# A change to a kernel

A Trainium2 kernel in raw Bass. Each change is traced through the code before it is run; then its result is given, and at the end why.

## The inputs

From the reference program:

~~~python
D_MODEL = 1024
BATCH = 1
SEQ = 256
DEPTH = 2
CTX_LEN = 256
GRID_W = 64
N_HEADS = 8
N_KV_HEADS = 2
HEAD_DIM = 64
ATTN_W = N_HEADS * HEAD_DIM
KV_W = N_KV_HEADS * HEAD_DIM
CONV_W = D_MODEL - ATTN_W
MIX_W = ATTN_W + CONV_W
IN_W = ATTN_W + 2 * KV_W + 2 * CONV_W
CONV_K = 31
D_FF = 2816
N_EXPERTS = 8
TOP_K = 2
Q_BLOCK = 128
ROPE_THETA = 10000.0
EPS = 1e-6
kernel_name = "hybrid_attn_conformer_moe_prefix_dit"
_drawn_inputs = setup_inputs
def setup_inputs(seed: int = 0) -> dict:
    key = jax.random.key(seed)
    ks = jax.random.split(key, 32)
    f32 = jnp.float32
    n_dense = (DEPTH + 1) // 2
    n_moe = DEPTH // 2
    def nrm(k, shape, scale):
        return jax.random.normal(k, shape, f32) * scale
    return dict(
        x=nrm(ks[0], (BATCH, SEQ, D_MODEL), 1.0),
        c=nrm(ks[1], (BATCH, D_MODEL), 1.0),
        ctx=nrm(ks[2], (BATCH, CTX_LEN, D_MODEL), 1.0),
        c_ctx=nrm(ks[3], (D_MODEL,), 1.0),
        w_ada=nrm(ks[4], (DEPTH, D_MODEL, 6 * D_MODEL), D_MODEL ** -0.5),
        b_ada=nrm(ks[5], (DEPTH, 6 * D_MODEL), 0.01),
        norm1_g=1.0 + nrm(ks[6], (DEPTH, D_MODEL), 0.01),
        w_in=nrm(ks[7], (DEPTH, D_MODEL, IN_W), D_MODEL ** -0.5),
        q_norm_g=1.0 + nrm(ks[8], (DEPTH, HEAD_DIM), 0.01),
        k_norm_g=1.0 + nrm(ks[9], (DEPTH, HEAD_DIM), 0.01),
        dw_w=nrm(ks[10], (DEPTH, CONV_K, CONV_W), CONV_K ** -0.5),
        dw_b=nrm(ks[11], (DEPTH, CONV_W), 0.01),
        conv_ln_g=1.0 + nrm(ks[12], (DEPTH, CONV_W), 0.01),
        conv_ln_b=nrm(ks[13], (DEPTH, CONV_W), 0.01),
        w_out=nrm(ks[14], (DEPTH, MIX_W, D_MODEL), MIX_W ** -0.5),
        norm2_g=1.0 + nrm(ks[15], (DEPTH, D_MODEL), 0.01),
        ffn_w1=nrm(ks[16], (n_dense, D_MODEL, D_FF), D_MODEL ** -0.5),
        ffn_w3=nrm(ks[17], (n_dense, D_MODEL, D_FF), D_MODEL ** -0.5),
        ffn_w2=nrm(ks[18], (n_dense, D_FF, D_MODEL), D_FF ** -0.5),
        router_w=nrm(ks[19], (n_moe, D_MODEL, N_EXPERTS), D_MODEL ** -0.5),
        router_b=nrm(ks[20], (n_moe, N_EXPERTS), 0.01),
        exp_w1=nrm(ks[21], (n_moe, N_EXPERTS, D_MODEL, D_FF), D_MODEL ** -0.5),
        exp_w3=nrm(ks[22], (n_moe, N_EXPERTS, D_MODEL, D_FF), D_MODEL ** -0.5),
        exp_w2=nrm(ks[23], (n_moe, N_EXPERTS, D_FF, D_MODEL), D_FF ** -0.5),
        final_g=1.0 + nrm(ks[24], (D_MODEL,), 0.01),
    )
def setup_inputs(seed=0):
    import zlib
    import numpy as np
    out = dict(_drawn_inputs(seed))
    spreads = {}
    factors = {'norm1_g': 8.0,
     'q_norm_g': 8.0,
     'k_norm_g': 8.0,
     'dw_b': 8.0,
     'conv_ln_g': 4.259,
     'conv_ln_b': 5.171,
     'router_b': 30.343,
     'final_g': 32.361,
     'norm2_g': 3.202}
    for name, (base, spread) in spreads.items():
        noise = np.random.default_rng([zlib.crc32(name.encode()), seed]).standard_normal(out[name].shape)
        drawn = base * np.exp(spread * noise) if base else spread * noise
        out[name] = __import__('jax').numpy.asarray(drawn.astype(out[name].dtype))
    for name, factor in factors.items():
        out[name] = (out[name] * factor).astype(out[name].dtype)
    return out
~~~

## The kernel

This version passes the check below. Parts that the changes do not touch are left out, as marked.

~~~python
from contextlib import ExitStack
import concourse.bass as bass
from concourse import mybir
ALU = mybir.AluOpType
ACT = mybir.ActivationFunctionType
F32 = mybir.dt.float32
F32R = mybir.dt.float32r
AX = mybir.AxisListType.X
P = 128
D = 1024
KT = D // P
S = 256
TT = 2 * S
HD = 64
NQ = 512
NC = 4
# ... lines 17 to 21 left out
NE = 8
EPS = 1e-6
BLOCK = 32
BLOCKS = 3
C = BLOCK * BLOCKS
# ... lines 27 to 31 left out
TAIL = OFF[4] + SLOT
RING = TAIL + 3 * D
# ... lines 34 to 43 left out
MOD_TURNS = [(0, 0), (0, 1), (0, 2), (1, 1), (1, 2), (1, 0)]
# ... lines 45 to 54 left out
CH = 3
WIDTH = [1024, 1024, 768]
NG = NE * CH
ROW_UNITS = [w // 256 for w in WIDTH]
SMALL = [1, 3, 5, 7]
LARGE = [i for i in range(NE) if i not in SMALL]
# ... lines 61 to 70 stand in the diff
def unit_numbers():
    h, y, n = {}, {}, 0
    for g in range(NG + 1):
        if g < NG:
# ... lines 75 to 83 left out
H_UNIT, Y_UNIT, UNITS = unit_numbers()
# ... lines 85 to 88 left out
def before(i, r, small, large):
    each = [small if p in SMALL else large for p in range(NE)]
    return r * sum(each) + sum(each[:i])
def before_group(g, r, small, large):
    return before(g // CH, r, CH * small, CH * large) + (g % CH) * (small if g // CH in SMALL else large)
CONSTS = ["ident", "mean_d", "mean_head", "mean_conv", "rot", "halves", "before", "ones"]
SEL = 8
# ... lines 96 to 105 left out
def backbone(nc, t, out):
    with ExitStack() as ctx:
        def sb(name, cols, rows=P):
            return ctx.enter_context(nc.sbuf_tensor(name, [rows, cols], F32))
        def sem(name):
            return ctx.enter_context(nc.semaphore(name))
        def view(name, cols, base, at):
            return nc.alloc_sbuf_tensor_at(name, [P, cols], F32R, offset=base + 4 * at)
# ... lines 114 to 116 left out
        tail_r = view("tail_halves", RING - TAIL, ring_base, TAIL)
        xT_base = nc.sbuf_base
        xT = sb("xT", KT * TT)
# ... lines 120 to 123 left out
        scr = sb("scratch", 8192)
        scr_r = view("scratch_halves", 8192, scr_base, 0)
        con_base = nc.sbuf_base
# ... lines 127 to 135 left out
        rw = sb("router_w", KT * NE)
# ... lines 137 to 149 left out
        bank = [ctx.enter_context(nc.psum_tensor(f"bank{i}", [P, 512], F32)) for i in range(8)]
        xv = xT[:, :].rearrange("p (c t) -> p c t", c=KT)
        hv = hT[:, :].rearrange("p (c t) -> p c t", c=KT)
# ... lines 153 to 156 left out
        ident = const("ident")
# ... lines 158 to 160 left out
        vtok = scr[:, 3072:3584].rearrange("p (n d) -> p n d", n=4)
        ypad = scr[:, 3584:3584 + 8 * (S + 2 * PAD)].rearrange("p (c s t) -> p c s t", c=NC, s=2)
        o = 3584 + 8 * (S + 2 * PAD)
        tmpA = [scr[:, o:o + 512], scr[:, o + 512:o + 1024]]
        rstd = scr[:, o + 1280:o + 1792]
        assert o + 1792 + 4 * P <= 8192
        acc = [ring[:, TAIL + i * 512:TAIL + (i + 1) * 512] for i in range(NC)]
# ... lines 168 to 177 stand in the diff
        rows_01, rows_2 = scr[:, 4096:4608], scr[:, 4608:5120]
        act_01, act_2 = scr[:, 5120:5632], scr[0:2 * BLOCK, 5632:6144]
        turned_at = [(scr[:, 6144:6656], scr[:, 6656:6912]), (held[:, 5376:5888], held[:, 5888:6144])]
# ... lines 181 to 189 stand in the diff
        def gathered_block(e, k, b):
            at = PLACE[e] * KT * C + k * C + b * BLOCK
            return held[:, at:at + BLOCK]
        def act_rows(b):
            return [act_01[0:HD, :], act_01[HD:P, :], act_2][b]
        def chunk_width(g):
            return WIDTH[g % CH] // 2
        def turned(g):
            return turned_at[g == NG - 1]
# ... lines 199 to 223 left out
        once = {n: sem(n) for n in ["norm_mm", "norm_inv", "norm_spread", "ks_mm", "ks_ready", "v_mm", "v_ready", "conv3", "mean_mm",
                                 "u_sig", "sc_mm", "nb_ready", "pv_mm", "mix_ready", "qk_norm", "qk_rot", "cd_ready", "cd_mm",
                                 "centred", "ln_sq", "ln_scaled", "key_inv", "key_spread"]}
        L = [{n: sem(f"{n}_{l}") for n in names} | once for l in range(2)]
        const_in, rest_in, rows_in, c_in, x_in, ctx_in, vec_in = (
            sem(n) for n in ["const_in", "rest_in", "rows_in", "c_in", "x_in", "ctx_in", "vec_in"])
        vec_mm, vec_ready, xt_mm, xt_even, xt_odd, silu_ready = (
            sem(n) for n in ["vec_mm", "vec_ready", "xt_mm", "xt_even", "xt_odd", "silu_ready"])
        f_mm, f_silu, a_ready, y_mm, x2 = sem("f_mm"), sem("f_silu"), sem("a_ready"), sem("y_mm"), sem("x2")
        hi_ready, lo_ready, y_part = sem("hi_ready"), sem("lo_ready"), sem("y_part")
        tok_mm, tok_ready, lg_mm, dm_ready, ed_ready, mask_ready, pos_mm, pos_ready = (
            sem(n) for n in ["tok_mm", "tok_ready", "lg_mm", "dm_ready", "ed_ready", "mask_ready",
# ... lines 236 to 243 stand in the diff
        row_kept, row_index, row_back, row_added = (
            sem(n) for n in ["row_kept", "row_index", "row_back", "row_added"])
        sqf, sumf, rootf, invf, outn, stored = (
            sem(n) for n in ["sqf", "sumf", "rootf", "invf", "outn", "stored"])
        mx_mm, mx_hi, mx_lo, hx_hi, hx_lo, h_ctx = (sem(n) for n in ["mx_mm", "mx_hi", "mx_lo", "hx_hi", "hx_lo", "h_ctx"])
        first_tap, q_root, q_inv, vT_ready = (
            sem(n) for n in ["first_tap", "q_root", "q_inv", "vT_ready"])
        norm_mm, norm_inv, norm_spread = once["norm_mm"], once["norm_inv"], once["norm_spread"]
        mod_mm, mod_row, mod_t, mod_done = sem("mod_mm"), sem("mod_row"), sem("mod_t"), sem("mod_done")
        filled = [sem(f"slot_filled_{s}") for s in range(SLOTS)]
        unit_in = [filled[s] if s < SLOTS and third == 0 else sem(f"unit_in_{s}_{third}") for s, third in RING_AT]
        dve_chain = sem("dve_chain")
        most_ready = sem("most_ready")
        eps_ready = sem("eps_ready")
# ... lines 258 to 260 left out
        def slot(n, k, w, at=0, halves=False):
# ... lines 262 to 321 left out
        last = {}
# ... lines 323 to 390 left out
        def query_column(pair):
            c, qt, _, sg = pair
            return 8 * c + 2 * (2 * sg + qt)
        def tap_order(l):
# ... lines 395 to 398 left out
            done, steps = [0] * NC, []
            before = {}
            for n, c in enumerate(order):
                steps.append((c, done[c] + 1, before.get(c)))
                before[c] = n + 1
                done[c] += 1
            assert done == ([0, TAPS - 4, TAPS - 1, TAPS - 1] if l else [TAPS - 1] * NC)
            return steps
        TAP_STEPS = [4 * (TAPS - 1), 3 * (TAPS - 1) - 3]
        DIAG_AT_TILE = 5
# ... lines 409 to 421 stand in the diff
            return r * sum(each) + sum(each[:i])
        pv = posm[:, 0:2 * NE].rearrange("p (e n) -> p e n", n=2)
        cv = comb[:, 0:2 * NE].rearrange("p (e n) -> p e n", n=2)
        placed, gate_last = (att[:, a:a + n].rearrange("p (e n) -> p e n", n=2) for a, n in ((16, 2 * NE), (32, 2)))
        of_position = scr[:, 7424:7488].rearrange("p (i e) -> p i e", e=NE)
        parts = scr[:, 7488:7616]
# ... lines 428 to 443 left out
        def _(sp):
# ... lines 445 to 457 left out
            def load(v, dst, src):
                if v >= UNITS_HELD:
                    sp.wait_ge(unit_done, v - UNITS_HELD + 1)
                elif v < 7:
                    sp.wait_ge(mx_mm, 2 * IN_TILES)
                else:
                    sp.wait_ge(L[1]["wo_mm"], 4 if v < 11 else KT)
                sp.dma_start(dst, src).then_inc(unit_in[v % UNITS_HELD], 16)
            def expert_weights(r):
# ... lines 467 to 469 left out
                def first(g):
# ... lines 471 to 501 left out
        def _(pe):
# ... lines 503 to 542 left out
            def modulate(l, b, n):
                turn = MOD_TURNS.index((l, b))
# ... lines 545 to 553 left out
            def turn_modulation(l, b):
                turn = MOD_TURNS.index((l, b))
# ... lines 556 to 573 left out
            for l in range(2):
# ... lines 575 to 731 left out
                U = pairs(l)
# ... lines 733 to 835 left out
                if l == 0:
# ... lines 837 to 884 left out
                    for d in range(KT):
                        norm_stat(L[1]["sq1"], hv, d, TT)
            pe.wait_ge(vec_in, 16 * 2)
            for k in range(KT):
                if k < 6:
# ... lines 890 to 896 stand in the diff
                    k = (b // 2) * 4 + c
# ... lines 898 to 906 stand in the diff
            pe.wait_ge(mask_ready, 1)
            mask = [small[:, 0:NE], small[:, NE:2 * NE]]
            mm(bank[5][:, 0:NE], const("before"), mask[0], start=True, stop=True)
            mm(bank[5][:, NE:2 * NE], const("before"), mask[1], start=True, stop=False)
            mm(bank[5][:, NE:2 * NE], const("ones"), mask[0], start=False, stop=True).then_inc(pos_mm, 1)
            mm(bank[4][:, 0:NE], const("ones"), mask[0], start=True, stop=False)
# ... lines 913 to 954 stand in the diff
            def scatter(n):
                for half in range(2):
# ... lines 957 to 962 stand in the diff
                    nq = chunk_width(g) // P
                    pe.wait_ge(a_tok, before_group(g, r, 2, 3) + 2)
                    for q in range(nq):
                        i = pe.transpose(s01[:, q * P:(q + 1) * P], act_01[:, q * P:(q + 1) * P], ident)
                    i.then_inc(a_mm, 1)
                    if g // CH not in SMALL:
                        pe.wait_ge(a_tok, before_group(g, r, 2, 3) + 3)
# ... lines 970 to 972 left out
                def pair(g, p):
                    e = g // CH
                    cw = chunk_width(g)
# ... lines 976 to 979 left out
                    for kk in range(2):
                        k = 2 * p + kk
                        for b in BLOCK_ORDER[e]:
                            ps = sums(g, b)
                            last = b == BLOCK_ORDER[e][-1]
                            for job in range(4):
                                w = w1 if (job < 2) == (b == 1) else w3
                                a = job % 2
                                i = mm(ps[BLOCK * job:BLOCK * (job + 1), 0:cw], gathered_block(e, k, b),
                                       w[:, kk, a * cw:(a + 1) * cw], start=(k == 0), stop=(k == KT - 1))
                                if kk == 1 and last and a == 1:
# ... lines 991 to 1041 stand in the diff
                    for p in range(KT // 2):
                        if g == 0:
                            pe.wait_ge(gathered, fill_of(0, p + 1, r))
# ... lines 1045 to 1073 stand in the diff
            rounds(pe, experts, last_scatter)
        @block.gpsimd
        def _(pool):
# ... lines 1077 to 1085 left out
        def _(act):
# ... lines 1087 to 1106 left out
            def norm_root(number, T, done, ps=bank[4]):
                act.wait_ge(norm_mm, number)
                f(rstd[0:T // 4, 0:P], ps[0:T // 4, 0:P], ACT.Sqrt, bias=eps[0:T // 4, 0:1]).then_inc(done, 1)
            def root(dst, bank_, T, stat, n, done):
                act.wait_ge(stat, n)
                f(dst[:, 0:T], bank_[:, 0:T], ACT.Sqrt, bias=eps[:, 0:1]).then_inc(done, 1)
# ... lines 1113 to 1117 left out
            for c in range(0, KT, 2):
                act.wait_ge(xt_mm, c + 1)
                f(xv[:, c, :], bank[c][:, :], ACT.Copy).then_inc(xt_even, 1)
# ... lines 1121 to 1123 left out
            def modulation_rows(l, b):
                turn = MOD_TURNS.index((l, b))
# ... lines 1126 to 1200 left out
            for l in range(2):
# ... lines 1202 to 1318 left out
                U = pairs(l)
                act.wait_ge(m["roped"], 4)
                for st in range(len(U) + 3):
                    p = st - 3
                    if 0 <= p < len(U) and p % 2 == 1:
                        c, _, _, sg = U[p]
# ... lines 1325 to 1355 left out
                for c in range(NC):
# ... lines 1357 to 1361 left out
                    f(mix_hi[l][NC + c], hv[:, NC + c, 0:TQ], ACT.Copy).then_inc(hx_hi, 1)
# ... lines 1363 to 1366 left out
                for c in range(KT):
                    if l == 0 and c < 4:
                        mixer_halves(0, IN_TILES + 4 + c)
                    act.wait_ge(m["x1"], ns * (c + 1))
                    f(sq2[:, c, 0:TQ], xv[:, c, 0:TQ], ACT.Square).then_inc(m["sq2"], 1)
# ... lines 1372 to 1382 left out
                if l == 0:
# ... lines 1384 to 1394 left out
                    for n in range(2, NF):
                        second_halves(n)
                        if n in (19, 20):
                            mixer_halves(1, 2 * n - 38)
                            mixer_halves(1, 2 * n - 37)
# ... lines 1400 to 1409 stand in the diff
                if r:
                    act.wait_ge(row_back, 64 * r)
                for z, (rows_, b, n) in enumerate([(rows_01, 0, HD), (rows_2, 2, BLOCK)][:BLOCKS_OF[e] - 1]):
                    act.wait_ge(yt_ready, before(e, r, 1, 2) + z + 1)
                    for half in range(2):
                        at = first_row(e) + b * BLOCK
# ... lines 1416 to 1431 stand in the diff
                    act.wait_ge(a_mm, before_group(g, r, 1, 2))
                    for n, b in enumerate(BLOCK_ORDER[e]):
                        if n < BLOCKS_OF[e] - 1:
                            act.wait_ge(h_done, before_group(g, r, 1, 2) + n + 1)
                        else:
                            act.wait_ge(unit_done, UNITS * r + H_UNIT[g, KT // 2 - 1, 1] + 1)
                        part = slice(0, HD) if b == 1 else slice(HD, P)
                        f(act_rows(b)[:, 0:cw], sums(g, b)[part, 0:cw], ACT.Silu).then_inc(a_silu, 1)
                def first_turned(g):
                    cw = chunk_width(g)
                    act.wait_ge(a_mm, before_group(g, r, 1, 2) + 1)
                    f(turned(g)[0][:, 0:cw], sums(g, 0)[:, 0:cw], ACT.Copy).then_inc(a_t01, 1)
                def rows_shifted(e):
                    act.wait_ge(unit_done, UNITS * r + Y_UNIT[CH * e + CH - 1, ROW_UNITS[CH - 1] - 1] + 1)
                    if (NE - 1) * r + e:
                        act.wait_ge(row_kept, kept_before(e, r))
                    for half in range(2):
                        f(rows_2[HD * half:HD * half + BLOCK, :],
                          bank[7][HD * half + BLOCK:HD * half + HD, :], ACT.Copy).then_inc(y_shift, 1)
                if r:
# ... lines 1452 to 1458 stand in the diff
                        rows_shifted(e - 1)
                    if g:
                        first_turned(g - 1)
                    if e and j == 1:
# ... lines 1463 to 1469 stand in the diff
                    gated(g)
                first_turned(NG - 1)
            def last_rows(r, last):
                if last:
                    act.wait_ge(gather_mm, FILLS * (r + 1))
                    act.dma_start(final_b, t["final_g"].rearrange("(a d) -> a d", a=1).to_broadcast([P, D])
# ... lines 1476 to 1483 left out
                    for n in range(2):
                        act.wait_ge(sumf, n + 1)
                        f(att[:, 6 + n:7 + n], att[:, 4 + n:5 + n], ACT.Sqrt, bias=eps[:, 0:1],
                          scale=1 / D).then_inc(rootf, 1)
            rounds(act, experts, last_rows)
        @block.vector
        def _(dve):
# ... lines 1491 to 1500 left out
            for c in range(1, KT, 2):
                dve.wait_ge(xt_mm, c + 1)
                dve.tensor_copy(xv[:, c, :], bank[c][:, :]).then_inc(xt_odd, 1)
# ... lines 1504 to 1508 left out
            def scale(c, T, done):
                tt(hv[:, c, 0:T], xv[:, c, 0:T], bank[5][:, 0:T], ALU.mult).then_inc(done, 1)
            def residual(ps, l, c, gate, sg, done):
                x = xv[:, c, sg * S:(sg + 1) * S]
                stt(out=x, in0=ps[:, sg * S:(sg + 1) * S], scalar=mods[l][:, gate + c, sg:sg + 1],
                    in1=x, op0=ALU.mult, op1=ALU.add).then_inc(done, 1)
# ... lines 1515 to 1531 left out
            def modulation(l, b):
                turn = MOD_TURNS.index((l, b))
# ... lines 1534 to 1536 left out
                ps = bank[7][:, :].rearrange("p (m q) -> p m q", q=32)[:, :, 0:2]
# ... lines 1538 to 1547 left out
            for l in range(2):
# ... lines 1549 to 1679 left out
                U = pairs(l)
                for st in range(len(U) + 1):
# ... lines 1682 to 1707 left out
                    if st:
                        n = TT - U[st - 1][2] * P
                        for hh in range(2):
# ... lines 1711 to 1713 left out
                            pr = prob[2 * ((st - 1) % 2) + hh][:, 0:n]
# ... lines 1715 to 1742 left out
                for c in range(KT + 2):
# ... lines 1744 to 1754 left out
                    if l == 0 and c >= 2:
                        dve.wait_ge(hi_ready, h_count(c - 2))
                        tt(h_lo[c - 2], hv[:, c - 2, :], h_hi[c - 2].bitcast(F32), ALU.subtract).then_inc(lo_ready, 1)
# ... lines 1758 to 1789 left out
            lg, r1, s1, lg2, r2, s2, t1 = (rt[:, 16 * i:16 * i + 16].rearrange("p (n e) -> p n e", n=2)
                                           for i in range(7))
            m1, q1, m2, q2, dm, ed, den, g1, g2 = (per_token(i) for i in range(9))
# ... lines 1793 to 1798 stand in the diff
            link(tt(r1, lg, spread(m1), ALU.is_equal))
            link(tt(r1, r1, rev, ALU.mult))
            link(dve.reduce_max(q1, r1, AX))
# ... lines 1802 to 1806 left out
            link(dve.reduce_max(q2, r2, AX))
            link(tt(s2, r2, spread(q2), ALU.is_equal))
            tt(masks, s1, s2, ALU.add).then_inc(mask_ready, 1)
# ... lines 1810 to 1821 stand in the diff
            def gates():
                dve.wait_ge(ed_ready, 1)
                link(ts(den, ed, 1.0, None, ALU.add))
# ... lines 1825 to 1833 left out
            def counted():
                dve.wait_ge(pos_mm, 2)
                dve.tensor_copy(held_by, bank[4][:, 0:NE]).then_inc(pos_ready, 1)
# ... lines 1837 to 1844 left out
            def ranked():
                dve.wait_ge(pos_ready, 2)
# ... lines 1847 to 1859 left out
                ts(most[:, :], den[:, 0:1], float(C), None, ALU.add).then_inc(most_ready, 1)
            def places_of_experts():
                link(by_expert(slots_by, con[:, CAP:CAP + NE]))
                link(by_expert(line_by, con[:, LINE:LINE + NE]))
                for n in range(2):
                    last = parts[:, 0:NE]
                    link(tt(last, of_position[:, NE - 1, :], cv[:, :, n], ALU.mult))
                    link(dve.reduce_sum(gate_last[:, 0, n:n + 1], last, AX))
            def rows_scaled(e, r):
                dve.wait_ge(unit_done, UNITS * r + Y_UNIT[CH * e + CH - 1, ROW_UNITS[CH - 1] - 1] + 1)
# ... lines 1870 to 1874 left out
                if e not in SMALL:
# ... lines 1876 to 1880 left out
                    i.then_inc(yt_ready, 1)
# ... lines 1882 to 1907 left out
            def choice_added(r, i):
# ... lines 1909 to 1912 left out
                else:
                    dve.wait_ge(row_copied, 5)
# ... lines 1915 to 1919 left out
            def add(r, i_):
# ... lines 1921 to 1923 left out
                dst = ftok[:, n, half, :]
                stt(out=dst, in0=bank[SCATTER_BANK[i_]][:, :], scalar=gate_last[:, 0, n:n + 1], in1=dst,
                    op0=ALU.mult, op1=ALU.add).then_inc(scatter_added, 1)
            def experts(r):
                def iota(i, n):
# ... lines 1929 to 1942 stand in the diff
                    i.then_inc(sel_ready, 1)
                def select_last():
                    if r:
                        dve.wait_ge(gather_mm, FILLS * r)
                    for n in range(2):
                        to = sel_last[n].rearrange("p (c t) -> p c t", t=HD)
                        slots_ = iota(NE - 1, HD).rearrange("p (c t) -> p c t", c=1).to_broadcast([P, 2, HD])
                        i = ts(to, slots_, placed[:, NE - 1, n:n + 1], None, ALU.is_equal)
                    i.then_inc(sel_ready, 1)
                def gated(g):
                    cw = chunk_width(g)
                    for n, b in enumerate(BLOCK_ORDER[g // CH]):
                        dve.wait_ge(a_silu, before_group(g, r, 2, 3) + n + 1)
                        part = slice(HD, P) if b == 1 else slice(0, HD)
                        dst = act_rows(b)[:, 0:cw]
                        tt(dst, dst, sums(g, b)[part, 0:cw], ALU.mult).then_inc(a_tok, 1)
                def second_turned(g):
                    cw = chunk_width(g)
# ... lines 1961 to 1980 stand in the diff
                for g in range(NG):
                    e, j = divmod(g, CH)
                    if e and j == 1:
# ... lines 1984 to 1991 stand in the diff
                        select_last()
                    elif g == NG - 1:
# ... lines 1994 to 1996 left out
            def last_rows(r, last):
# ... lines 1998 to 2023 left out
def tables():
# ... lines 2025 to 2041 left out
    cols = [np.asarray(i[:, None] % 32 == np.arange(SEL)[None, :], np.float32)]
# ... lines 2043 to 2046 left out
    for row in (np.where(np.arange(NE) == 0, -4096, np.arange(NE)), RANK_OF_POSITION,
                [slots(i) for i in range(NE)], [first_row(i) for i in range(NE)]):
        cols.append(np.broadcast_to(np.asarray(row, np.float32), (P, NE)))
    return np.ascontiguousarray(np.concatenate(cols, axis=1), dtype=np.float32)
# ... lines 2051 to 2068 left out
~~~

## The check

Each version is built for the chip and then run in the instruction-level simulator with its race detector on. The run must end, and the outputs must be finite and agree with the reference within bounds. A version can fail by a data race, a semaphore race, a deadlock, NaN or inf, wrong values, a read of memory that it has not written, or a refusal by the build. The simulator fills memory that was never written with NaN and refuses most reads of bytes that still belong to an earlier tile.

## Change 1, to the kernel above

~~~diff
--- before.py
+++ after.py
@@ -61,10 +61,14 @@
 RANK_OF_POSITION = [0] + [1 + (SMALL + LARGE[1:]).index(i) for i in range(1, NE)]
 BLOCKS_OF = [2 if i in SMALL else BLOCKS for i in range(NE)]
 BLOCK_ORDER = [[1, 0] if i in SMALL else [0, 1, 2] for i in range(NE)]
-SELECTS = 4
 PLACE = [3, 4, 5, 6, 1, 2, 3, 0]
-GATHERS = [(0,), (1, 2, 3), (7, 4, 5, 6)]
-FILLS = 4 + KT + KT + 1
+GATHERS = [(0,), (1,), (2, 3), (7, 4, 5, 6)]
+FILL_ROWS = [2, 2, 2, 1]
+FILL_STEPS = [None, [(1, 0), (1, 1), (2, 0), (2, 1)], [(4, 0), (4, 1), (5, 0), (5, 1)],
+              [(g, p) for g in (10, 11) for p in range(4)]]
+FIRST_FILL = [0, 4, 8, 12]
+FILLS = 21
+SELECTS = len(GATHERS) + 1
 def unit_at(v):
     s, third = RING_AT[v % UNITS_HELD]
     return OFF[0] + s * SLOT + third * UNIT
@@ -168,10 +172,8 @@
         tmpB = [ring[:, TAIL + 2048 + i * 512:TAIL + 2560 + i * 512] for i in range(2)]
         aT = [scr[:, i * 512:(i + 1) * 512] for i in range(16)] + \
              [ring[:, TAIL + i * 512:TAIL + (i + 1) * 512] for i in range(6)]
-        rest_c = view("row_rest_constants", 512, con_base, SEL + P)
-        h2_hi = scr_r[:, 0:2048].rearrange("p (n d) -> p n d", n=2)
-        h2_lo = [[tail_r[:, 2048:2560], tail_r[:, 2560:3072]], [scr_r[:, 7680:8192], rest_c[:, :]]]
-        lgT = scr[0:NE, 4096:4096 + S]
+        h2_rows = scr[:, 0:2048].rearrange("p (n d) -> p n d", n=2)
+        lgT = [scr[0:NE, 4096 + n * P:4096 + (n + 1) * P] for n in range(2)]
         ftok = scr[:, 2048:4096].rearrange("p (n h d) -> p n h d", n=2, h=2)
         final_b = ring[:, TAIL + 2048:TAIL + 3072]
         held = nc.alloc_sbuf_tensor_at("gathered", [P, 3 * 2048], F32, offset=xT_base + 4 * 2048)
@@ -181,9 +183,9 @@
         gate_b = scr[:, 6912:7424]
         chosen = [held[:, 768 + i * D:768 + (i + 1) * D] for i in range(4)]
         to_token = held[:, 4864:5120].rearrange("p (n t) -> p n t", n=2)
-        xT_r = view("xT_halves", KT * TT, xT_base, 0)
-        sel_first = [xT_r[:, n * TT + S:n * TT + S + C] for n in range(2)]
-        sel_later = [xT_r[:, (2 + n) * TT:(2 + n) * TT + 4 * C] for n in range(2)]
+        sel_at = [[xT[:, n * TT + S:n * TT + S + C] for n in range(2)],
+                  [xT[:, (2 + n) * TT + S:(2 + n) * TT + S + C] for n in range(2)]] + \
+                 [[xT[:, (2 + n) * TT:(2 + n) * TT + C * len(m)] for n in range(2)] for m in GATHERS[2:]]
         sel_last = [xT[:, n * TT:n * TT + P] for n in range(2)]
         def unit(v, n):
             return ring[:, unit_at(v):unit_at(v) + 2 * n].rearrange("p (k n) -> p k n", k=2)
@@ -236,8 +238,8 @@
                              "pos_mm", "pos_ready"])
         h2_late, gate_ready, final_in, lg_ready = sem("h2_late"), sem("gate_ready"), sem("final_in"), sem("lg_ready")
         unit_done, h_done = sem("unit_done"), sem("h_done")
-        sel_ready, tok_rest, gather_mm, gathered, row_mm, row_copied = (
-            sem(n) for n in ["sel_ready", "tok_rest", "gather_mm", "gathered", "row_mm", "row_copied"])
+        sel_ready, gather_mm, gathered, row_mm, row_copied = (
+            sem(n) for n in ["sel_ready", "gather_mm", "gathered", "row_mm", "row_copied"])
         a_silu, a_tok, a_mm, a_t01, a_t2 = (sem(n) for n in ["a_silu", "a_tok", "a_mm", "a_t01", "a_t2"])
         y_shift, yt_ready, scatter_mm, scatter_added = (
             sem(n) for n in ["y_shift", "yt_ready", "scatter_mm", "scatter_added"])
@@ -409,13 +411,14 @@
         DIAG_AT_HEAD = [4, 4, 3, 2, 1, 0, 0]
         segs = [[0, 1], [0]]
         def fill_of(turn, i, r):
-            return FILLS * r + [0, 4, 4 + KT][turn] + i
+            return FILLS * r + FIRST_FILL[turn] + i
         def fills_at(g, spot):
-            e, j = divmod(g, CH)
-            return [(e // 2 + 1, 4 * (j - 1) + spot)] if e in (0, 2) and j else []
+            return [(turn, FILL_STEPS[turn].index((g, spot))) for turn in (1, 2, 3) if (g, spot) in FILL_STEPS[turn]]
         def fill_sums(g, spot):
             return sums(g - 1, 2 - spot % 2)
         FIRST_FILL_BANK = [7, 6, 5, 3]
+        ROW_STEP = CH
+        ROW_BANK = [5, 2, 5, 2, 5]
         SCATTER_BANK = [0, 1, 2, 5]
         def kept_before(i, r):
             each = [32 if p in SMALL else 64 for p in range(NE - 1)]
@@ -890,7 +893,9 @@
                     pe.wait_ge(L[1]["h2_ready"], k + 1)
                 else:
                     pe.wait_ge(h2_late, k - 5)
-                i = mm(bank[4][0:NE, 0:S], rw[:, k * NE:(k + 1) * NE], hv[:, k, 0:S], start=(k == 0), stop=(k == KT - 1))
+                for n in range(2):
+                    i = mm(bank[4][32 * n:32 * n + NE, 0:P], rw[:, k * NE:(k + 1) * NE], hv[:, k, n * P:(n + 1) * P],
+                           start=(k == 0), stop=(k == KT - 1))
             i.then_inc(lg_mm, 1)
             def rows_turned(b):
                 for c in range(4):
@@ -898,9 +903,9 @@
                     i = pe.transpose(bank[b][:, c * P:(c + 1) * P], hv[:, k, (b % 2) * P:(b % 2 + 1) * P], ident)
                 i.then_inc(tok_mm, 1)
             rows_turned(0)
-            pe.wait_ge(lg_ready, 1)
+            pe.wait_ge(lg_ready, 2)
             for n in range(2):
-                i = pe.transpose(bank[6][:, n * NE:(n + 1) * NE], lgT[:, n * P:(n + 1) * P], ident[0:NE, 0:NE])
+                i = pe.transpose(bank[6][:, n * NE:(n + 1) * NE], lgT[n], ident[0:NE, 0:NE])
             i.then_inc(lg_mm, 1)
             for b in range(1, 4):
                 rows_turned(b)
@@ -913,42 +918,30 @@
             mm(bank[4][:, 0:NE], const("ones"), mask[1], start=False, stop=True).then_inc(pos_mm, 1)
             def landed_unit(v):
                 pe.wait_ge(unit_in[v % UNITS_HELD], unit_base[v % UNITS_HELD] + 16 * (v // UNITS_HELD + 1))
-            def gather_first(r, i_):
-                pe.wait_ge(sel_ready, SELECTS * r + 1)
-                if r == 0:
-                    pe.wait_ge(tok_ready, 2 if i_ < 2 else 4)
-                    pe.wait_ge(tok_rest, 2 if i_ < 2 else 4)
-                ps = bank[FIRST_FILL_BANK[i_]]
-                for c in range(2):
-                    k = 2 * i_ + c
-                    for v in range(2):
-                        for n in range(2):
-                            rows_ = h2_lo[n][k // 4][:, (k % 4) * P:(k % 4 + 1) * P] if v else h2_hi[:, n, k * P:(k + 1) * P]
-                            i = mm(ps[:, c * C:(c + 1) * C], rows_, sel_first[n],
-                                   start=(v == 0 and n == 0), stop=(v == 1 and n == 1))
-                i.then_inc(gather_mm, 1)
-            def gather_later(r, turn, k, ps):
+            def gather(r, turn, i_, ps):
                 pe.wait_ge(sel_ready, SELECTS * r + turn + 1)
-                for v in range(2):
+                cols = C * len(GATHERS[turn])
+                for c in range(FILL_ROWS[turn]):
+                    k = FILL_ROWS[turn] * i_ + c
+                    if r + turn == 0:
+                        pe.wait_ge(tok_ready, 2 if k < KT // 2 else 4)
                     for n in range(2):
-                        rows_ = h2_lo[n][k // 4][:, (k % 4) * P:(k % 4 + 1) * P] if v else h2_hi[:, n, k * P:(k + 1) * P]
-                        cols = C * len(GATHERS[turn])
-                        i = mm(ps[:, 0:cols], rows_, sel_later[n][:, 0:cols],
-                               start=(v == 0 and n == 0), stop=(v == 1 and n == 1))
+                        i = mm(ps[:, c * cols:(c + 1) * cols], h2_rows[:, n, k * P:(k + 1) * P], sel_at[turn][n],
+                               start=(n == 0), stop=(n == 1))
                 i.then_inc(gather_mm, 1)
             def residual_rows(pr):
                 half, n = divmod(pr, 2)
                 for c in range(4):
-                    i = pe.transpose(bank[4 + pr][:, c * P:(c + 1) * P], xv[:, 4 * half + c, n * P:(n + 1) * P], ident)
+                    i = pe.transpose(bank[ROW_BANK[pr + 1]][:, c * P:(c + 1) * P], xv[:, 4 * half + c, n * P:(n + 1) * P], ident)
                 i.then_inc(row_mm, 1)
             def gate_rows():
                 for half in range(2):
                     for c in range(4):
-                        i = mm(bank[3][HD * half:HD * half + HD, c * P:(c + 1) * P],
+                        i = mm(bank[ROW_BANK[0]][HD * half:HD * half + HD, c * P:(c + 1) * P],
                                mods[1][:, 40 + 4 * half + c, 0:1].to_broadcast([P, HD]), ident, start=True, stop=True)
                 i.then_inc(row_mm, 1)
             def slots_of_tokens(r, ps):
-                pe.wait_ge(sel_ready, SELECTS * r + 4)
+                pe.wait_ge(sel_ready, SELECTS * (r + 1))
                 for n in range(2):
                     i = pe.transpose(ps[:, n * P:(n + 1) * P], sel_last[n], ident)
                 i.then_inc(gather_mm, 1)
@@ -957,6 +950,39 @@
                     part = slice(HD * half, HD * half + HD)
                     mm(bank[SCATTER_BANK[2 * n + half]][:, :], to_token[part, n, :], rows_01[part, :],
                        start=True, stop=True).then_inc(scatter_mm, 1)
+            def second_unit(r, g, u):
+                e, j = divmod(g, CH)
+                cw = chunk_width(g)
+                at01, at2 = turned(g)
+                v = UNITS * r + Y_UNIT[g, u]
+                w2 = unit(v, D)
+                if u == 0:
+                    pe.wait_ge(a_t01, NG * r + g + 1)
+                    if e not in SMALL:
+                        pe.wait_ge(a_t2, before_group(g, r, 0, 1) + 1)
+                    if j == 0 and NE * r + e:
+                        pe.wait_ge(yt_ready, before(e, r, 1, 2))
+                landed_unit(v)
+                first, last = j == 0 and u == 0, j == CH - 1 and u == ROW_UNITS[j] - 1
+                def at(tile):
+                    return divmod(tile, cw // P)
+                for i_ in range(2):
+                    a, q = at(2 * u + i_)
+                    for half in range(2):
+                        for b in range(2):
+                            c0 = q * P + b * HD + a * BLOCK
+                            quarter = slice((2 * half + b) * BLOCK, (2 * half + b + 1) * BLOCK)
+                            i = mm(bank[6][quarter, :], at01[:, c0:c0 + BLOCK], w2[:, i_, half * 512:(half + 1) * 512],
+                                   start=(first and i_ == 0), stop=(last and i_ == 1))
+                    if i_ == 0 and e not in SMALL:
+                        for half in range(2):
+                            for i2 in range(2):
+                                a2, q2 = at(2 * u + i2)
+                                c0 = q2 * HD + a2 * BLOCK
+                                quarter = slice((2 * half + i2) * BLOCK, (2 * half + i2 + 1) * BLOCK)
+                                mm(bank[7][quarter, :], at2[:, c0:c0 + BLOCK], w2[:, i2, half * 512:(half + 1) * 512],
+                                   start=first, stop=last)
+                i.then_inc(unit_done, 1)
             def experts(r):
                 def turn(g):
                     s01, s2 = sums(g, 0), sums(g, 1)
@@ -991,51 +1017,20 @@
                                     i.then_inc(unit_done, 1)
                             if k == KT - 1 and not last:
                                 i.then_inc(h_done, 1)
-                def second_unit(g, u):
-                    e, j = divmod(g, CH)
-                    cw = chunk_width(g)
-                    at01, at2 = turned(g)
-                    v = UNITS * r + Y_UNIT[g, u]
-                    w2 = unit(v, D)
-                    if u == 0:
-                        pe.wait_ge(a_t01, NG * r + g + 1)
-                        if e not in SMALL:
-                            pe.wait_ge(a_t2, before_group(g, r, 0, 1) + 1)
-                        if j == 0 and NE * r + e:
-                            pe.wait_ge(yt_ready, before(e, r, 1, 2))
-                    landed_unit(v)
-                    first, last = j == 0 and u == 0, j == CH - 1 and u == ROW_UNITS[j] - 1
-                    def at(tile):
-                        return divmod(tile, cw // P)
-                    for i_ in range(2):
-                        a, q = at(2 * u + i_)
-                        for half in range(2):
-                            for b in range(2):
-                                c0 = q * P + b * HD + a * BLOCK
-                                quarter = slice((2 * half + b) * BLOCK, (2 * half + b + 1) * BLOCK)
-                                i = mm(bank[6][quarter, :], at01[:, c0:c0 + BLOCK], w2[:, i_, half * 512:(half + 1) * 512],
-                                       start=(first and i_ == 0), stop=(last and i_ == 1))
-                        if i_ == 0 and e not in SMALL:
-                            for half in range(2):
-                                for i2 in range(2):
-                                    a2, q2 = at(2 * u + i2)
-                                    c0 = q2 * HD + a2 * BLOCK
-                                    quarter = slice((2 * half + i2) * BLOCK, (2 * half + i2 + 1) * BLOCK)
-                                    mm(bank[7][quarter, :], at2[:, c0:c0 + BLOCK], w2[:, i2, half * 512:(half + 1) * 512],
-                                       start=first, stop=last)
-                    i.then_inc(unit_done, 1)
                 if r:
                     pe.wait_ge(yt_ready, before(0, r, 1, 2))
                     pe.wait_ge(scatter_added, 4 * r)
                 for i_ in range(4):
-                    gather_first(r, i_)
+                    gather(r, 0, i_, bank[FIRST_FILL_BANK[i_]])
                 for g in range(NG):
                     e, j = divmod(g, CH)
-                    if e in (0, 2) and j == 2:
-                        pe.wait_ge(gathered, fill_of(e // 2 + 1, 4, r))
-                    if e in (1, 3) and j == 0:
-                        pe.wait_ge(gathered, fill_of(e // 2 + 1, KT, r))
+                    for turn_ in (1, 2, 3):
+                        if g in [step + 1 for step, _ in FILL_STEPS[turn_]]:
+                            done = [step < g for step, _ in FILL_STEPS[turn_]].count(True)
+                            pe.wait_ge(gathered, fill_of(turn_, done, r))
                     if g == 1 and r == 0:
+                        pe.wait_ge(pos_ready, 2)
+                    if g == ROW_STEP + 1 and r == 0:
                         pe.wait_ge(row_copied, 5)
                     if g == NG - 1:
                         pe.wait_ge(gathered, FILLS * (r + 1))
@@ -1045,29 +1040,29 @@
                         pair(g, p)
                         if g and p == 0:
                             turn(g - 1)
-                        if g + r == 0 and p == 1:
-                            pe.wait_ge(L[1]["x1"], KT)
-                            pe.wait_ge(gathered, 4)
-                            pe.wait_ge(pos_ready, 2)
-                            for pr in range(4):
-                                residual_rows(pr)
-                            gate_rows()
+                        if g == ROW_STEP and r == 0:
+                            if p == 0:
+                                pe.wait_ge(L[1]["x1"], KT)
+                                gate_rows()
+                            else:
+                                pe.wait_ge(row_copied, p)
+                            residual_rows(p)
                         for turn_, k in fills_at(g, p):
                             if p == 1 and (g - 1) // CH not in SMALL:
                                 pe.wait_ge(a_t2, before_group(g - 1, r, 0, 1) + 1)
                             if p >= 2:
                                 pe.wait_ge(gathered, fill_of(turn_, k - 1, r))
-                            gather_later(r, turn_, k, fill_sums(g, p))
+                            gather(r, turn_, k, fill_sums(g, p))
                         if g == NG - 2 and p == 2:
                             slots_of_tokens(r, sums(g - 1, 2))
                     if g:
                         for u in range(ROW_UNITS[(g - 1) % CH]):
                             if g == NG - 1 and u == 2:
                                 turn(g)
-                            second_unit(g - 1, u)
+                            second_unit(r, g - 1, u)
+            def last_scatter(r, last):
                 for u in range(ROW_UNITS[CH - 1]):
-                    second_unit(NG - 1, u)
-            def last_scatter(r, last):
+                    second_unit(r, NG - 1, u)
                 pe.wait_ge(yt_ready, before(0, r + 1, 1, 2))
                 for n in range(2):
                     scatter(n)
@@ -1400,10 +1395,10 @@
                         if n == 21:
                             mixer_halves(1, 4)
             act.wait_ge(lg_mm, 1)
-            f(lgT, bank[4][0:NE, 0:S], ACT.Copy).then_inc(lg_ready, 1)
+            f(lgT[1], bank[4][32:32 + NE, 0:P], ACT.Copy).then_inc(lg_ready, 1)
             for b in range(4):
                 act.wait_ge(tok_mm, b + 1)
-                f(h2_hi[:, b % 2, (b // 2) * 512:(b // 2 + 1) * 512], bank[b][:, :], ACT.Copy).then_inc(tok_ready, 1)
+                f(h2_rows[:, b % 2, (b // 2) * 512:(b // 2 + 1) * 512], bank[b][:, :], ACT.Copy).then_inc(tok_ready, 1)
             act.wait_ge(dm_ready, 1)
             f(rt[:, 122:124], rt[:, 120:122], ACT.Exp).then_inc(ed_ready, 1)
             def rows_kept_of(e, r):
@@ -1416,16 +1411,13 @@
                         act.dma_start(rows_kept[at:at + n, half * 512:(half + 1) * 512],
                                       rows_[HD * half:HD * half + n, :]).then_inc(row_kept, 16)
             def experts(r):
-                def gathered_first(i_):
-                    act.wait_ge(gather_mm, fill_of(0, i_ + 1, r))
-                    at = (PLACE[0] * KT + 2 * i_) * C
-                    f(held[:, at:at + 2 * C], bank[FIRST_FILL_BANK[i_]][:, 0:2 * C], ACT.Copy).then_inc(gathered, 1)
-                def gathered_later(turn, k, ps):
-                    act.wait_ge(gather_mm, fill_of(turn, k + 1, r))
+                def gathered_rows(turn, i_, ps):
+                    act.wait_ge(gather_mm, fill_of(turn, i_ + 1, r))
+                    m, ks = len(GATHERS[turn]), FILL_ROWS[turn]
                     at = PLACE[GATHERS[turn][0]] * KT * C
-                    n = len(GATHERS[turn])
-                    to = held[:, at:at + n * KT * C].rearrange("p (b k t) -> p b k t", b=n, k=KT)
-                    f(to[:, :, k, :], ps[:, 0:n * C].rearrange("p (b t) -> p b t", b=n), ACT.Copy).then_inc(gathered, 1)
+                    to = held[:, at:at + m * KT * C].rearrange("p (b k t) -> p k b t", b=m, k=KT)
+                    f(to[:, ks * i_:ks * i_ + ks, :, :], ps[:, 0:ks * m * C].rearrange("p (k b t) -> p k b t", k=ks, b=m),
+                      ACT.Copy).then_inc(gathered, 1)
                 def gated(g):
                     cw = chunk_width(g)
                     e = g // CH
@@ -1452,7 +1444,7 @@
                     act.wait_ge(row_added, 4 * r)
                     act.wait_ge(scatter_mm, 4 * r)
                 for i_ in range(4):
-                    gathered_first(i_)
+                    gathered_rows(0, i_, bank[FIRST_FILL_BANK[i_]])
                 for g in range(NG):
                     e, j = divmod(g, CH)
                     if e and j == 1 and e - 1 not in SMALL:
@@ -1463,7 +1455,7 @@
                         rows_kept_of(e - 1, r)
                     for p in range(KT // 2):
                         for turn_, k in fills_at(g, p):
-                            gathered_later(turn_, k, fill_sums(g, p))
+                            gathered_rows(turn_, k, fill_sums(g, p))
                     if g == NG - 2:
                         act.wait_ge(gather_mm, FILLS * (r + 1))
                         f(held[:, 4864:5120], sums(g - 1, 2)[:, 0:2 * P], ACT.Copy).then_inc(gathered, 1)
@@ -1793,6 +1785,8 @@
             rev = both(con[:, REV:REV + NE])
             masks = small[:, 0:2 * NE].rearrange("p (n e) -> p n e", n=2)
             counts = bank[5][:, 0:2 * NE].rearrange("p (n e) -> p n e", n=2)
+            dve.wait_ge(lg_mm, 1)
+            dve.tensor_copy(lgT[0], bank[4][0:NE, 0:P]).then_inc(lg_ready, 1)
             dve.wait_ge(lg_mm, 2)
             link(tt(lg, bank[6][:, 0:2 * NE].rearrange("p (n e) -> p n e", n=2), both(rb[:, :]), ALU.add))
             link(dve.reduce_max(m1, lg, AX))
@@ -1810,12 +1804,6 @@
             tt(dm, m2, m1, ALU.subtract).then_inc(dm_ready, 1)
             dve.wait_ge(mask_ready, 1)
             link(ts(lg2, masks, -BIG, BIG, ALU.mult, ALU.add))
-            def rows_rest_of(b):
-                dve.wait_ge(tok_ready, b + 1)
-                n, half = b % 2, b // 2
-                tt(h2_lo[n][half], bank[b][:, :], h2_hi[:, n, half * 512:(half + 1) * 512].bitcast(F32),
-                   ALU.subtract).then_inc(tok_rest, 1)
-            rows_rest_of(0)
             dve.wait_ge(pos_mm, 1)
             tt(pv.rearrange("p e n -> p n e"), counts, lg2, ALU.add).then_inc(pos_ready, 1)
             dve.wait_ge(pos_ready, 1)
@@ -1929,14 +1917,16 @@
                     at = IOTA + r * slots(i)
                     return con[:, at:at + n]
                 def select(turn):
-                    if turn == 0 and r:
-                        dve.wait_ge(gather_mm, fill_of(0, 4, r - 1))
-                    elif turn == 1:
-                        dve.wait_ge(*((gather_mm, fill_of(2, KT, r - 1)) if r else (row_mm, 4)))
+                    if turn < 2 and r:
+                        dve.wait_ge(gather_mm, fill_of(3, KT, r - 1))
                     elif turn == 2:
-                        dve.wait_ge(gather_mm, fill_of(1, KT, r))
+                        dve.wait_ge(gather_mm, fill_of(1, 4, r))
+                        if r == 0:
+                            dve.wait_ge(row_mm, 5)
+                    elif turn == 3:
+                        dve.wait_ge(gather_mm, fill_of(2, 4, r))
                     for n in range(2):
-                        to = (sel_later if turn else sel_first)[n]
+                        to = sel_at[turn][n]
                         for i_, e in enumerate(GATHERS[turn]):
                             at = (placed if turn else pv)[:, e, n:n + 1]
                             i = ts(to[:, i_ * C:(i_ + 1) * C], iota(e, C), at, None, ALU.is_equal)
@@ -1961,20 +1951,17 @@
                     dve.wait_ge(a_mm, before_group(g, r, 1, 2) + 2)
                     dve.tensor_copy(turned(g)[1][:, 0:cw // 2], sums(g, 1)[:, 0:cw // 2]).then_inc(a_t2, 1)
                 def rows_copied():
+                    dve.wait_ge(row_mm, 1)
+                    dve.tensor_copy(gate_b, bank[ROW_BANK[0]][:, :]).then_inc(row_copied, 1)
                     for pr in range(4):
                         half, n = divmod(pr, 2)
-                        dve.wait_ge(row_mm, pr + 1)
-                        dve.tensor_copy(ftok[:, n, half, :], bank[4 + pr][:, :]).then_inc(row_copied, 1)
-                    dve.wait_ge(row_mm, 5)
-                    dve.tensor_copy(gate_b, bank[3][:, :]).then_inc(row_copied, 1)
+                        dve.wait_ge(row_mm, pr + 2)
+                        dve.tensor_copy(ftok[:, n, half, :], bank[ROW_BANK[pr + 1]][:, :]).then_inc(row_copied, 1)
                 select(0)
                 if r == 0:
-                    for b in range(1, 4):
-                        rows_rest_of(b)
                     counted()
                     gates()
                     ranked()
-                    rows_copied()
                 select(1)
                 if r == 0:
                     places_of_experts()
@@ -1984,8 +1971,12 @@
                         rows_scaled(e - 1, r)
                     if g and (g - 1) // CH not in SMALL:
                         second_turned(g - 1)
-                    if g == 5:
+                    if g == ROW_STEP:
+                        if r == 0:
+                            rows_copied()
                         select(2)
+                    elif g == 7:
+                        select(3)
                     elif g == 8:
                         rows_found(r)
                     elif g == 16:
~~~

### Trace

1. The hunks in order.
- Tables: `GATHERS` has four turns, `FILL_ROWS=[2,2,2,1]`, `FIRST_FILL=[0,4,8,12]`, `FILLS=21`, `SELECTS=5`.
- Views: `h2_hi`/`h2_lo` become fp32 `h2_rows` (scr 0:2048); `lgT` becomes two pieces; `sel_at` replaces `sel_first`/`sel_later` in xT.
- Semaphores: `tok_rest` goes.
- `fill_of`, `fills_at`, `ROW_STEP=3`, `ROW_BANK=[5,2,5,2,5]`.
- PE: router sums split over bank 4 partitions 0:8 and 32:40; `lg_ready` waits 2; one `gather`; row transposes move to g=3; `second_unit` is hoisted, and its last uses move into `last_scatter`.
- ACT: copies `lgT[1]`; one `gathered_rows`.
- DVE: copies `lgT[0]`; `rows_rest_of` goes; new `select` waits; `rows_copied` moves to g=3; `select(3)` at g=7.

2. Router logits. Do two interleaved groups in bank 4 clear each other's bits? Outputs start at partitions 0 and 32, each 8 rows. The Trainium skill's PSUM page limits a first matmul's clearing to the bank and the 32-partition quadrants written, so k=1..7 accumulate properly. ACT reads 32:40 while DVE reads 0:8: same bank, different quadrants, which that page measured as clean. Both wait `lg_mm` 1, carried by the last matmul. PE waits `lg_ready` 2; there are exactly two increments, so neither order can satisfy it early. Both pieces land on partitions 0:8, matching `ident[0:NE, 0:NE]`. Bank 4 is rewritten after `mask_ready`, later than both reads.

3. Token rows. `rows_turned(b)` puts token half b%2 and channel half b//2 in bank b; ACT copies it to the matching part of `h2_rows`. In `gather(0,0,i_)`, k=0..3 waits `tok_ready` 2 and k=4..7 waits 4. For k=0, b=0 and b=1 are needed: count 2. For k=4, all four: count 4. Bank 3 is the fourth first-fill bank and is written after `tok_ready` 4. The removed DVE subtraction was the other reader of banks 0..3, so dropping the `tok_rest` wait leaves no reader uncovered.

4. Does the first fill overwrite `hv` while it is read? `held` starts at xT column 2048, so its columns from 2048 are expected to lie on hT (the allocation of hT is left out). Place 3 starts at 2304. ACT reaches `gathered_rows` after its own wait for `tok_mm` 4, so the transposes and router matmuls are finished. Closed.

5. Selection columns. Turn 0: 256:352 and 768:864. Turn 1: 1280:1376 and 1792:1888. `residual_rows` reads tokens 0:256 of each 512-column chunk, so neither is touched before g=3. Turn 2: 1024:1216 and 1536:1728, inside token columns of chunks 2 and 3. Can it destroy the residual? `select(2)` waits `row_mm` 5 at r=0, after gate rows and all four residual turns. Turn 3: 1024:1408 and 1536:1920, overlapping turns 1 and 2. It waits `gather_mm` 12, and turn 2 had waited 8. In a later round turns 0 and 1 wait for the previous turn 3. `sel_last` sits at 0:128 and 512:640, after the residual reads.

6. Gather extents. A turn's k count: 4*2, 4*2, 4*2, 8*1, always 8. PSUM widths: 192, 192, 384, 384, all below 512. The second start in a bank clears bits, but the first column group is already complete and its data stays. Destinations: expert 1 place 4; experts 2,3 places 5,6; 7,4,5,6 places 0..3. Place 6 ends at 7*768=5376, within 6144. The ACT output has three free dimensions (k step 96, b step 768, t step 1), and its input order (k b t) equals the PE writing order. Half 1 of the residual is in held 0:2048; places 0..2 are first written at g=10, after the g=4 wait `row_copied` 5. Place 3 is reused at g=10, after groups 0..2 are done with expert 0.

7. Banks. The body of `sums` is left out; the first-fill banks and old row banks fit even groups in 0,1,2 and odd ones in 3,4,5. Group 1 needs bank 4, whose totals DVE reads in `counted`; the added `pos_ready` 2 wait orders it. Banks 3 and 5 were first-fill banks; group 0's `gathered` 4 covers them.
- Turn 1: g=1 uses banks 2,1; g=2 waits `gathered` 4+2=6. g=2 uses 5,4; g=3 waits 8.
- Turn 2: g=4 uses 5,4; g=5 waits 10. g=5 uses 2,1; g=6 waits 12.
- Turn 3: at g=10, p=2, k=2 waits 13, so fill 0 has left the same bank; p=3 waits 14. g=11 waits 16, g=12 waits 20. Slots give 21.
For spot 1 after a large group the `a_t2` wait frees sums(g-1,1). After a small group `turn` has waited `a_tok` +2, and no second transpose writes that bank.

8. Rows at g=3. Expert 1 is small, so bank 5 is idle; bank 2 was block 2 of group 2, whose gate reads are covered by `turn(2)` waiting `a_tok` +3. p=0: gate rows in 5, residual 0 in 2. p=1: `row_copied` 1, then 5 again. p=2: 2, then bank 2. p=3: 3, then bank 5. DVE waits `row_mm` 1..5 in this order. Bank 5's turn-1 fill had been read by `gathered` 8. g=4 waits 5 before using either bank.

9. Is there a cycle at g=3? DVE does `second_turned(2)`, needing the p=0 transposes, then `rows_copied`, then `select(2)` (count 8 already reached), then `gated(3)`. PE at g=3 needs `a_tok` of group 2, gathers through g=2, these copies, the turned copies of group 2 (`a_t01`, `a_t2`) and the landed weight units. At g=1 PE needs `sel_ready` 2; DVE needs `pos_mm` and ACT's exponential for it, never group 1. `select(3)` needs gathers from g=5. No cycle.

10. Do DVE writes lose an ordering with the removed waits? `ranked` and its work areas come after `lg_mm` 2 and `pos_mm` 2, later than norm uses of that scratch. `select(1)` reads `placed` soon after `ranked`. The old intervening `row_mm` waits depended on no DVE work later than `pos_ready` 2, so they never fenced it either; its `link` lines are left out. `gate_b` and `ftok` are first needed by `rows_scaled(0)` at g=4 and later additions; both are written at g=3.

11. `second_unit` moved. `sums`, `turned` and `landed_unit` are visible in the PE scope. Its final two or more units now run at the head of `last_scatter`, before the `yt_ready` wait that depends on them. `rounds` is left out; `last_rows` receiving both r and `last`, with scatter counts 4*r, indicates one call per round, so the units still run once. `last` is local inside `second_unit`.

12. No fault was found. The riskiest new access is `select(2)` writing over chunks 2 and 3 of the residual, closed by `dve.wait_ge(row_mm, 5)`; next is the bank 5/2 alternation, closed by `pe.wait_ge(row_copied, p)`. Remaining doubt lies in the unprinted `rounds`, `sums` and any leftover use of removed names. fp32 gathers keep the values at least as accurate. The forecast is a pass.

Verdict before the run: it passes the check (chance of passing: 86 in 100).

### Result

The version passed the check. It also gave the right result on a Trainium2 chip.

## Why change 1 passed

A near version failed with a data race:

~~~text
PsumBankConflict: PSUM bank conflict (core 0): PE WRITE(bank6) and the earlier PE WRITE(bank6) both use PSUM bank 6, partitions 0-31, and nothing orders them: the earlier instruction is PE instruction #4040 and engine PE is only synchronized with PE instructions through #4035. PSUM collision: two Tensor Engine matmuls from different row tiles (stationary operands at SBUF partitions 0 and 32, tiling mode 32x128) write the same PSUM bank quadrant (partitions 0-127 and 0-127) without ordering. The PE array runs different row tiles of one tiling mode concurrently; on trn2 this is NRT error 1004 (PSUM_COLLISION) at 4 or more fp32 columns per matmul and silently wrong sums at 1-2 columns.
[cut]
~~~

From that version to this one:

~~~diff
--- before.py
+++ after.py
@@ -174,5 +174,5 @@
              [ring[:, TAIL + i * 512:TAIL + (i + 1) * 512] for i in range(6)]
         h2_rows = scr[:, 0:2048].rearrange("p (n d) -> p n d", n=2)
-        lgT = [scr[32 * n:32 * n + NE, 4096:4096 + P] for n in range(2)]
+        lgT = [scr[0:NE, 4096 + n * P:4096 + (n + 1) * P] for n in range(2)]
         ftok = scr[:, 2048:4096].rearrange("p (n h d) -> p n h d", n=2, h=2)
         final_b = ring[:, TAIL + 2048:TAIL + 3072]
@@ -906,6 +906,5 @@
             pe.wait_ge(lg_ready, 2)
             for n in range(2):
-                own = slice(32 * n, 32 * n + NE)
-                i = pe.transpose(bank[6][:, n * NE:(n + 1) * NE], lgT[n], ident[own, own])
+                i = pe.transpose(bank[6][:, n * NE:(n + 1) * NE], lgT[n], ident[0:NE, 0:NE])
             i.then_inc(lg_mm, 1)
             for b in range(1, 4):
@@ -1397,5 +1396,5 @@
                             mixer_halves(1, 4)
             act.wait_ge(lg_mm, 1)
-            f(lgT[0], bank[4][0:NE, 0:P], ACT.Copy).then_inc(lg_ready, 1)
+            f(lgT[1], bank[4][32:32 + NE, 0:P], ACT.Copy).then_inc(lg_ready, 1)
             for b in range(4):
                 act.wait_ge(tok_mm, b + 1)
@@ -1788,5 +1787,5 @@
             counts = bank[5][:, 0:2 * NE].rearrange("p (n e) -> p n e", n=2)
             dve.wait_ge(lg_mm, 1)
-            dve.tensor_copy(lgT[1], bank[4][32:32 + NE, 0:P]).then_inc(lg_ready, 1)
+            dve.tensor_copy(lgT[0], bank[4][0:NE, 0:P]).then_inc(lg_ready, 1)
             dve.wait_ge(lg_mm, 2)
             link(tt(lg, bank[6][:, 0:2 * NE].rearrange("p (n e) -> p n e", n=2), both(rb[:, :]), ALU.add))
~~~

The easiest place to break is the pair of router transposes. Both write `bank[6]`, all 128 partitions, in adjacent 8-column ranges, with no wait between them. In the passing version `lgT = [scr[0:NE, 4096 + n * P:4096 + (n + 1) * P] for n in range(2)]` starts both pieces at SBUF partition 0, read with `ident[0:NE, 0:NE]`, so both instructions use the same row tile.

The near version put the pieces at `scr[32 * n:32 * n + NE, ...]` and used `ident[own, own]`. Its message names stationary operands at partitions 0 and 32, tiling mode 32x128, both writing bank 6. That matches those lines. Disjoint columns do not help.

The deciding rule is in the message and in the Trainium skill's PSUM page: TensorE writes from different row tiles must not hit one bank and quadrant together. The simulator applied it to the near version, and the passing version ran correctly on a chip.

The new router sums do use two output positions in bank 4, `32 * n:32 * n + NE`. Those are column tiles over different quadrants, which the page allows. The copy that moves `bank[4][32:32 + NE, 0:P]` into `lgT[1]` at partition 0 brings the second piece back to the common row tile. Which engine makes which copy likely does not matter to the conflict; not run separately.

The trace in hindsight. Step 2 decides the router part: "Both pieces land on partitions 0:8" is the true reason. It tests that only against the identity's shape, though, and never asks about two unfenced transposes into bank 6; the row-tile rule is missing. Step 12 names `select(2)` as the riskiest access instead. The recounted waits stand: 6, 8, 10, 12, 13, 14, 16, 20 and 21. Steps 4, 7, 10 and 11 lean on the unprinted hT allocation, `sums`, `link` and `rounds`; the pass settles those doubts for the simulator, and the chip gave the right result. In step 11 the moved tail is exactly three units, since `ROW_UNITS[CH - 1]` is 768 // 256.

To carry over. When a change splits a small TensorE operand into pieces, compare the start partitions of the stationary operands of neighbouring instructions that write one PSUM bank and quadrant: in one tiling mode, starts in different row tiles need ordering or a separate bank or quadrant, even with disjoint output columns.
